# A change to a kernel

A Trainium2 kernel in raw Bass. Each change is traced through the code before it is run; then its result is given, and at the end why.

## The inputs

From the reference program:

~~~python
D_MODEL = 1024
BATCH = 1
SEQ = 512
DEPTH = 1
DEC_BATCH = 8
DEC_SEQ = 4
PAST_LEN = 4096
PAGE_SIZE = 128
W_MIX = 512
N_BRANCH = 4
RG_BLOCKS = 8
RG_BLOCK = W_MIX // RG_BLOCKS
RG_CONV = 4
RG_C = 8.0
CONF_CONV = 31
POOL_WINDOWS = (2, 4, 8, 16)
POOL_GROUPS = len(POOL_WINDOWS)
POOL_GW = W_MIX // POOL_GROUPS
POOL_BUF = max(POOL_WINDOWS) - 1
SC_CONV = 3
D_FF = -(-8 * D_MODEL // (3 * 256)) * 256
IN_COLS = 8 * W_MIX + N_BRANCH * D_MODEL
ALPHA = (2 * DEPTH) ** 0.25
BETA = (8 * DEPTH) ** -0.25
LN_EPS = 1e-5
kernel_name = "hybrid_rglru_conformer_pool_shortconv_decode_step"
~~~

The reference program's inputs, by name, type and shape:

~~~text
x_prompt: float32 [1, 512, 1024]
x_sample: float32 [8, 4, 1024]
state_rglru_h: float32 [1, 8, 512]
state_rglru_conv: float32 [1, 8, 3, 512]
state_conformer_conv: float32 [1, 8, 30, 512]
state_pool: float32 [1, 8, 15, 512]
state_shortconv: float32 [1, 8, 2, 512]
w_in: float32 [1, 1024, 8192]
rg_conv_w: float32 [1, 4, 512]
rg_conv_b: float32 [1, 512]
rg_w_a: float32 [1, 8, 64, 64]
rg_b_a: float32 [1, 512]
rg_w_x: float32 [1, 8, 64, 64]
rg_b_x: float32 [1, 512]
rg_lambda: float32 [1, 512]
cf_conv_w: float32 [1, 31, 512]
cf_conv_b: float32 [1, 512]
cf_ln_g: float32 [1, 512]
cf_ln_b: float32 [1, 512]
pool_w: float32 [1, 4, 128, 128]
pool_scale: float32 [1, 512]
sc_conv_w: float32 [1, 3, 512]
w_branch: float32 [1, 4, 512, 1024]
w_out: float32 [1, 1024, 1024]
ln1_g: float32 [1, 1024]
ln1_b: float32 [1, 1024]
w_ff_gate: float32 [1, 1024, 2816]
w_ff_up: float32 [1, 1024, 2816]
w_ff_down: float32 [1, 2816, 1024]
ln2_g: float32 [1, 1024]
ln2_b: float32 [1, 1024]
~~~

## The kernel

This version passes the check below. Parts that the changes do not touch are left out, as marked.

~~~python
from contextlib import ExitStack
import concourse.bass as bass
from concourse import mybir
F32 = mybir.dt.float32
F32R = mybir.dt.float32r
ALU = mybir.AluOpType
ACT = mybir.ActivationFunctionType
ds = bass.ds
P = 128
D = 1024
W = 512
SEQ = 512
B, T = 8, 4
NT = SEQ + B * T
HALF = NT // 2
FF = 2816
KD, KW, KF = D // P, W // P, FF // P
RING = 4
RG_TAPS, CF_TAPS, SC_TAPS, POOL_BUF = 4, 31, 3, 15
ALPHA = 2.0 ** 0.25
EPS = 1e-5
A_X, A_GATE, B_VAL, B_GATE, C_IN, D_B, D_C, D_H = range(8)
IN_ORDER = (B_VAL, B_GATE, D_C, D_H, D_B, C_IN, A_X, A_GATE)
GATE_COL = 8 * W
BRANCH_ORDER = (3, 2, 0, 1)
U_MIX = KW * 8
U_OUT = U_MIX + 4 * 2 * KD
U_FF = U_OUT + KD
U_DOWN = U_FF + 2 * KF
# ... lines 30 to 33 left out
V_RGB, V_BA, V_BX, V_LAM = V_RGW + 4, V_RGW + 5, V_RGW + 6, V_RGW + 7
V_CFW = V_RGW + 8
V_CFB = V_CFW + CF_TAPS
V_CFG, V_CFLB, V_PSC = V_CFB + 1, V_CFB + 2, V_CFB + 3
# ... lines 38 to 42 left out
        self.eng, self.sem, self.base, self.local = eng, sem, 0, 0
        self.start = 0
    def link(self, ins):
        ins.then_inc(self.sem, 1)
        self.local += 1
        return self.base + self.local
    def after(self, value):
        self.eng.wait_ge(self.sem, value)
    def enter(self, i, per):
        self.start += self.local if isinstance(self.base, int) else 0
        self.base, self.local, self.per = i * per + self.start, 0, per
# ... lines 54 to 56 left out
        self.base, self.local = self.start, 0
    def flush(self):
        self.start += self.local
        self.base, self.local = self.start, 0
def build(nc, i_, o_):
    with ExitStack() as ctx:
        def sem(name):
            return ctx.enter_context(nc.semaphore(name))
        CH = NT * 4
        base = (nc.sbuf_base + 63) // 64 * 64
        top = [base]
# ... lines 68 to 74 stand in the diff
            name_of[0] = name
            return nc.alloc_sbuf_tensor_at(name, shape, dt, offset=offset)
        def new(name, shape, dt):
            n = 4
            for s in shape[1:]:
                n *= s
            name_of[0] = name
            return at(name, shape, dt, take(n))
        x_hi = new("x_hi", [P, KD, NT], F32R)
# ... lines 84 to 87 left out
        at_f = take(KD * CH)
        at_s = take(4 * CH)
# ... lines 90 to 101 stand in the diff
        S = [at(f"scr{j}", [P, NT], F32, at_s + j * CH) for j in range(4)]
        y = [new(f"y{j}", [P, 2 * KW, NT], F32R) for j in range(3)]
        xc = new("xc", [P, KW, NT], F32)
        agate = new("agate", [P, KW, NT], F32)
# ... lines 106 to 124 stand in the diff
        igate = at("igate", [P, KW, NT], F32, at_y + KW * CH)
        h_rows = at("h_rows", [1 + B, W], F32, at_u + 4 * CH)
# ... lines 127 to 134 stand in the diff
        misc_tok = at("misc_tok", [M_ROWS, W], F32, at_i + 4 * D)
        conf_tok = at("conf_tok", [120, 2, W], F32, at_i + 4 * D + 4 * W)
# ... lines 137 to 140 left out
        PAD_A, PAD_B, PAD_C, PAD_D = RG_TAPS - 1, CF_TAPS - 1, POOL_BUF, SC_TAPS - 1
# ... lines 142 to 149 left out
        ax_pad = pad("ax_pad", padded(PAD_A))
        glu_pad = pad("glu_pad", padded(PAD_B))
        cin_pad = pad("cin_pad", padded(PAD_C))
        dch_pad = pad("dch_pad", padded(PAD_D))
        b_val, b_sig, d_b, d_c = (pad(n, NT) for n in ("b_val", "b_sig", "d_b", "d_c"))
        acc = [pad(f"acc{j}", padded(PAD_C)) for j in range(2)]
        main = ctx.enter_context(nc.psum_tensor("main", [P, 4, 512], F32))
        aux = ctx.enter_context(nc.psum_tensor("aux", [P, 4, 512], F32))
        def slot(s):
            return main[:, 2 * s:2 * s + 2, 0:HALF]
        def aslot(s):
            return aux[:, 2 * s:2 * s + 2, 0:HALF]
        def halves(ap):
            return ap.rearrange("p (h n) -> p h n", h=2)
        def steps(ap):
            return ap.rearrange("p (b t) -> p b t", b=B)
        def pr(buf, w, first, n=SEQ):
            return buf[:, first:first + n]
        def sa(buf, w, first, n=T, b0=0, b1=B):
            return steps(buf[:, w + SEQ:w + SEQ + B * (w + T)])[:, b0:b1, first:first + n]
# ... lines 170 to 182 left out
        unit_done = sem("unit_done")
        tile_out = [sem("tile_out0"), sem("tile_out1")]
        glu_made, db_used, cin_used, ax_used = map(
            sem, ("glu_made", "db_used", "cin_used", "ax_used"))
        tails_taken, tails_out, tails_stored = sem("tails_taken"), sem("tails_out"), sem("tails_stored")
# ... lines 188 to 190 left out
        yd_ready = sem("yd_ready")
        side_done, side_out = sem("side_done"), sem("side_out")
        yc_ready, sqrt_ready = sem("yc_ready"), sem("sqrt_ready")
        yc_split = sem("yc_split")
        ya_ready, yb_ready = sem("ya_ready"), sem("yb_ready")
        h_turned, h_copied = sem("h_turned"), sem("h_copied")
        bsq_ready, bvar_ready, bstd_ready, bnorm_ready, bsig_ready = map(
            sem, ("bsq_ready", "bvar_ready", "bstd_ready", "bnorm_ready", "bsig_ready"))
        merged_ready = sem("merged_ready")
        r_ready, rsq_ready, stat_done = sem("r_ready"), sem("rsq_ready"), sem("stat_done")
        var_ready, std_ready = sem("var_ready"), sem("std_ready")
# ... lines 202 to 209 stand in the diff
        w_out = i_["w_out"].rearrange("a (k p) n -> p (a k) n", p=P)
        w_g = i_["w_ff_gate"].rearrange("a (k p) n -> p (a k) n", p=P)
# ... lines 212 to 215 left out
        o_x = o_["y_prompt"].rearrange("a (j p) d -> p (a j) d", p=P)
        o_s = o_["y_sample"].rearrange("b t d -> (b t) d")
        def rows2(ap):
            return ap.rearrange("a b w -> (a b) w")
# ... lines 220 to 223 left out
        def _(sp):
            nc.disable_value_cache = True
            def unit(u, s, src):
                if not (isinstance(u, int) and u < RING):
                    sp.wait_ge(w_lo_ready, u - (RING - 1))
                sp.dma_start(raw[s][:, 0:src.shape[1], :], src).then_inc(raw_landed[s], 16)
# ... lines 230 to 252 left out
            for q, n in enumerate(BRANCH_ORDER):
                with sp.Fori(1, KD // 2 + 1) as i_1:
                    i = i_1 - 1
                    for mm in range(2):
                        u = i * 4 + (U_MIX + 16 * q + 2 * mm)
                        unit(u, 2 * mm, w_in[:, :, ds(i * (2 * P) + (GATE_COL + D * n + P * mm), P)])
                        unit(u + 1, 2 * mm + 1, w_br[:, n * KW:(n + 1) * KW, ds(i * (2 * P) + P * mm, P)])
            with sp.Fori(1, KD // RING + 1) as i_1:
                i = i_1 - 1
                for m in range(RING):
                    unit(i * RING + (U_OUT + m), m, w_out[:, :, ds(i * (RING * P) + m * P, P)])
            with sp.Fori(1, KF // 2 + 1) as i_1:
                i = i_1 - 1
                for mm in range(2):
# ... lines 267 to 272 stand in the diff
                    k = 0
                    for part, n in enumerate(DOWN_SPLIT):
                        j = 3 * m + part
                        unit(i * 12 + (U_DOWN + j), j % RING, w_d[:, k:k + n, ds(i * (4 * P) + m * P, P)])
                        k += n
# ... lines 278 to 291 stand in the diff
        def _(pool):
            pool.memset(ident[:, :], 0.0).then_inc(consts, 1)
            pool.wait_ge(consts, 1)
            pool.affine_select(out=ident[:, :], in_=ident[:, :], compare_op=ALU.not_equal, fill=1.0,
                               base=0, pattern=[[-1, P]], channel_multiplier=1).then_inc(ident_ready, 1)
            pool.memset(sm_raw[:, :, :], 0.0).then_inc(sm_zeroed, 1)
            pool.memset(ones[:, :], 1.0).then_inc(consts, 1)
            pool.memset(glu_pad[:, 0:PAD_B], 0.0).then_inc(glu_made, 1)
            pool.memset(dch_pad[:, 0:PAD_D], 0.0)
# ... lines 301 to 306 stand in the diff
                window = 2 << c
                for j in range(c):
# ... lines 309 to 312 left out
            pool.memset(d_b[:, 0:1], 0.0).then_inc(db_used, 1)
# ... lines 314 to 332 left out
            for k in range(KD):
                pool.wait_ge(x1_hi_ready, k + 1)
                pool.tensor_tensor(x_lo[:, k, :], merged[:, k, :], x_hi[:, k, :].bitcast(F32),
                                   ALU.subtract).then_inc(x1_lo_ready, 1)
            with pool.Fori(0, 2 * KF // RING) as i:
                for u in range(RING):
                    lo(i * RING + (U_FF + u), u, 8)
# ... lines 340 to 345 stand in the diff
            def hi(u, s):
                act.wait_ge(raw_landed[s], (u // RING) * 16 + 16 if isinstance(u, int) else u_quot(u, s))
                act.activation(w_hi[s][:, :, :], raw[s][:, :, :], ACT.Copy).then_inc(w_hi_ready, 1)
# ... lines 349 to 380 left out
            for g in range(2):
                act.wait_ge(turned, KD + 3 + g)
                act.activation(confT[:, 2 * g:2 * g + 2, :],
                               main[:, 2 + g, 0:480].rearrange("p (c n) -> p c n", c=2), ACT.Copy)\
                   .then_inc(conf_ready if g == 0 else tile_out[1], 1)
# ... lines 386 to 388 left out
            for u in range(1, RING):
                hi(u, u)
            act.wait_ge(lam_ready, 1)
# ... lines 392 to 431 stand in the diff
                act.activation(st_p[:, :], aux[0:30, 1, 0:4 * P], ACT.Copy)
                act.activation(st_ax[:, :], aux[0:24, 2, 0:P], ACT.Copy)
                act.activation(st_sc[:, :], aux[0:16, 2, P:2 * P], ACT.Copy).then_inc(tails_out, 1)
                act.wait_ge(tails_out, c + 2)
                cols = ds(c * P, P)
                for dst, r0, r1, src in (
                        ("sample_cf", 0, 120, st_s[:, 0:P]), ("sample_cf", 120, 240, st_s[:, P:2 * P]),
                        ("sample_pool", 0, 120, st_s[:, 2 * P:3 * P]),
                        ("prompt_rgc", 0, 3, st_p[27:30, 0:P]), ("prompt_cf", 0, 30, st_p[:, P:2 * P]),
                        ("prompt_pool", 0, 15, st_p[15:30, 2 * P:3 * P]),
# ... lines 442 to 448 stand in the diff
                hi(u + RING, s)
# ... lines 450 to 466 stand in the diff
                                       scale=miscT[:, c, V_PSC:V_PSC + 1]).then_inc(side_out, 1)
                        act.wait_ge(side_out, c + 1)
                        act.activation(Y_C[:, c, :], pool_t[:, c, :], ACT.Copy).then_inc(yc_ready, 1)
                    for c in range(KW):
                        act.wait_ge(side_done, KW + 2 * c + 1)
# ... lines 472 to 476 left out
                        act.activation(halves(igate[:, c, :]), aslot(1), ACT.Sigmoid,
                                       bias=miscT[:, c, V_BX:V_BX + 1]).then_inc(side_out, 1)
                        act.wait_ge(side_out, KW + 2 * c + 1)
                        own.link(act.activation(th[:, c, :], rgate[:, :], ACT.Tanh,
                                                scale=spv[:, 7, c:c + 1]))
                    act.wait_ge(act_own, KW)
                    act.wait_ge(yc_split, KW)
# ... lines 484 to 497 stand in the diff
                act.activation(S[m % 2][:, :], merged[:, m, :], ACT.Square).then_inc(rsq_ready, 1)
            def layer_norm_tail(j):
                act.wait_ge(var_ready, j + 1)
                act.activation(S[3][:, :], S[3][:, :], ACT.Sqrt).then_inc(std_ready, 1)
                for k in range(KD):
                    act.wait_ge(norm_ready, j * KD + k + 1)
                    act.activation(merged[:, k, :], merged[:, k, :], ACT.Identity,
                                   scale=lnT[:, 16 * j + k:16 * j + k + 1],
                                   bias=lnT[:, 16 * j + 8 + k:16 * j + 9 + k]).then_inc(affine_ready, 1)
                    if j == 0:
                        act.wait_ge(affine_ready, k + 1)
                        act.activation(x_hi[:, k, :], merged[:, k, :], ACT.Copy).then_inc(x1_hi_ready, 1)
# ... lines 510 to 513 left out
            with act.Fori(0, KF // 2) as i:
                for mm in range(2):
                    u = i * 4 + (U_FF + 2 * mm)
                    act.wait_ge(unit_done, u + 1)
                    act.activation(halves(S[mm][:, :]), slot(0), ACT.Silu).then_inc(tile_out[0], 1)
                    hi(u + RING, 2 * mm)
# ... lines 520 to 537 stand in the diff
                n = len(pairs)
                for k, (wh, wl, xh, xl) in enumerate(pairs):
# ... lines 540 to 544 left out
            def unit(u, s, xs, ps_slot, first=True, last=True, n0=0, ready=None):
                pe.wait_ge(w_lo_ready, u + 1)
                n = len(xs)
                for k, (xh, xl) in enumerate(xs):
                    if ready:
                        pe.wait_ge(ready, k + 1)
                    for j, (w, x) in enumerate(((w_lo, xh), (w_hi, xl), (w_hi, xh))):
                        for h in range(2):
                            mm = pe.matmul(slot(ps_slot)[:, h, :], w[s][:, k, :],
                                           x[:, h * HALF:(h + 1) * HALF],
                                           start=(first and k == 0 and j == 0),
                                           stop=(last and k == n - 1 and j == 2))
                mm.then_inc(unit_done, 1)
# ... lines 558 to 593 left out
            pe.wait_ge(misc_ready, 1)
# ... lines 595 to 605 stand in the diff
                                              (dch_pad, PAD_D))):
                    pe.transpose(aux[0:30, 1, j * P:j * P + P], buf[:, w + SEQ - 30:w + SEQ], ident[:, :])
                pe.wait_ge(rows_packed, c + 1)
                for j in range(3):
                    pe.transpose(aux[0:120, 0, j * P:j * P + P], packed[:, 120 * j:120 * j + 120], ident[:, :])
# ... lines 611 to 616 stand in the diff
                if q == 1:
                    pe.wait_ge(sm_lo_ready, 1)
                    for j in range(3 * KW):
                        if j < KW:
                            c, t, src = j, 2 * KW + j, Y_C
                        else:
                            c = (j - KW) // 2
                            t, src = ((j - KW) % 2) * KW + c, Y_A
                        if j >= 2:
# ... lines 626 to 658 stand in the diff
                    for h in range(2):
# ... lines 660 to 671 stand in the diff
            pe.wait_ge(tile_out[0], U_FF // 2 + 1)
            unit(U_FF, 0, x_in, 0, ready=x1_lo_ready)
            pe.wait_ge(tile_out[1], U_FF // 2 + 1)
            unit(U_FF + 1, 1, x_in, 1)
            with pe.Fori(0, KF // 2 - 1) as i:
                for j in range(2):
                    t2_ = i * 2 + (U_FF // 2 + 2 + j)
                    pe.wait_ge(tile_out[0], t2_)
                    unit(i * 4 + (U_FF + 2 + 2 * j), (2 + 2 * j) % RING, x_in, 0)
                    pe.wait_ge(tile_out[1], t2_)
                    unit(i * 4 + (U_FF + 3 + 2 * j), (3 + 2 * j) % RING, x_in, 1)
            pe.wait_ge(tile_out[0], U_DOWN // 2)
# ... lines 684 to 689 stand in the diff
                k = 0
                for part, n in enumerate(DOWN_SPLIT):
                    u = U_DOWN + 3 * m + part
                    if m == 0 and part == 2:
                        pe.wait_ge(hid_lo_ready, KF)
                    unit(u, u % RING, [(h_hi[:, k + j, :], h_lo[:, k + j, :]) for j in range(n)], m % 2,
# ... lines 696 to 718 stand in the diff
            link, after = ch.link, ch.after
# ... lines 720 to 856 left out
            def product(q, i, mm):
                u = i * 4 + (U_MIX + 16 * q + 2 * mm)
                ve.wait_ge(tile_out[0], i * 2 + ((U_MIX + 16 * q) // 2 + mm + 2))
                ve.wait_ge(unit_done, u + 2)
                m = i * 2 + mm
                if q == 0:
                    ve.tensor_tensor(halves(merged[:, m, :]), slot(1), halves(sig[mm][:, :]), ALU.mult)\
                      .then_inc(tile_out[1], 1)
                    return
                ve.tensor_tensor(halves(prod[:, :]), slot(1), halves(sig[mm][:, :]), ALU.mult)\
                  .then_inc(tile_out[1], 1)
                ve.wait_ge(tile_out[1], i * 2 + ((U_MIX + 16 * q) // 2 + mm + 2))
                v = link(ve.tensor_tensor(merged[:, m, :], merged[:, m, :], prod[:, :], ALU.add))
                after(v)
                if q == 3:
                    split(merged[:, m, :], Y_C[:, m, :], Y_A[:, m, :]).then_inc(merged_ready, 1)
            def recurrence(c):
# ... lines 874 to 888 left out
                link(ve.tensor_copy(h_last[:, c, 1:1 + B],
                                    steps(s_x[:, SEQ:NT])[:, :, T - 1:T].rearrange("p b o -> p (b o)")))
# ... lines 891 to 950 stand in the diff
                    after(link(ve.tensor_tensor(merged[:, k, :], merged[:, k, :], S[2][:, :], ALU.subtract)))
# ... lines 952 to 958 stand in the diff
            with ve.Fori(0, KF // 2) as i:
                for mm in range(2):
                    f = i * 2 + mm
                    ve.wait_ge(tile_out[0], i * 2 + (U_FF // 2 + mm + 2))
                    ve.wait_ge(unit_done, i * 4 + (U_FF + 2 * mm + 2))
                    ve.tensor_tensor(halves(S[2 + mm][:, :]), slot(1), halves(S[mm][:, :]), ALU.mult)\
                      .then_inc(tile_out[1], 1)
                    ve.wait_ge(tile_out[1], i * 2 + (U_FF // 2 + mm + 2))
                    ve.wait_ge(hid_hi_ready, f + 1)
# ... lines 968 to 979 stand in the diff
PER_B = 4
# ... lines 981 to 989 left out
def kernel(**inputs):
# ... lines 991 to 994 left out
    arrays, ins, outs = {}, {}, {}
# ... lines 996 to 998 left out
        ins[name] = nc.dram_tensor(f"in_{name}", a.shape, mybir.dt.from_np(a.dtype), kind="ExternalInput").ap()
    for name, shape in _OUTS:
        outs[name] = nc.dram_tensor(f"out_{name}", shape, F32, kind="ExternalOutput").ap()
# ... lines 1002 to 1004 left out
~~~

## The check

Each version is built for the chip and then run in the instruction-level simulator with its race detector on. The run must end, and the outputs must be finite and agree with the reference within bounds. A version can fail by a data race, a semaphore race, a deadlock, NaN or inf, wrong values, a read of memory that it has not written, or a refusal by the build. The simulator fills memory that was never written with NaN and refuses most reads of bytes that still belong to an earlier tile.

## Change 1, to the kernel above

~~~diff
--- before.py
+++ after.py
@@ -68,7 +68,7 @@
         def take(nbytes):
             at = top[0]
             top[0] += (nbytes + 31) // 32 * 32
-            assert top[0] <= nc.sbuf_usable_end, (name_of[0], top[0])
+            assert top[0] <= nc.sbuf_usable_end, (name_of[0], top[0], nc.sbuf_usable_end)
             return at
         name_of = [""]
         def at(name, shape, dt, offset):
@@ -90,12 +90,16 @@
         ident = new("ident", [P, P], F32)
         ones = new("ones", [P, P], F32)
         miscT = new("miscT", [P, KW, M_ROWS], F32)
+        at_v = top[0]
         confT = new("confT", [P, KW, B * 30], F32)
         poolT = new("poolT", [P, KW, B * POOL_BUF], F32)
         lnT = new("lnT", [P, 32], F32)
         inv_count = new("inv_count", [P, KW, POOL_BUF], F32)
         widen = new("widen", [P, KW, 4], F32)
         spv = new("spv", [P, 8, KW], F32)
+        bn = new("bn", [P, SEQ // P + 1, KD, 6], F32)
+        bn_mv = new("bn_mv", [P, SEQ // P + 1, 2], F32)
+        bn_rs = new("bn_rs", [P, SEQ // P + 1, 2], F32)
         h_last = new("h_last", [P, KW, 1 + B], F32)
         at_r = top[0]
         merged = at("merged", [P, KD, NT], F32, at_f)
@@ -106,19 +110,23 @@
         bconv = new("bconv", [P, KW, NT], F32)
         sm_hi = new("sm_hi", [P, 12, P], F32R)
         sm_lo = new("sm_lo", [P, 12, P], F32R)
-        at_st = take(4 * 128 * 10 )
-        at_u = take(6 * CH)
+        at_sig = take(2 * CH)
+        at_u = take(5 * CH)
+        at_st = at_u + 4 * 400
         st_s = at("st_s", [120, 3 * P], F32, at_st)
         st_p = at("st_p", [30, 4 * P], F32, at_st + 4 * 3 * P)
         st_ax = at("st_ax", [24, P], F32, at_st + 4 * 7 * P)
         st_sc = at("st_sc", [16, P], F32, at_st + 4 * 8 * P)
-        sig = [at(f"sig{j}", [P, NT], F32, at_st + j * CH) for j in range(2)]
+        sig = [at(f"sig{j}", [P, NT], F32, at_sig + j * CH) for j in range(2)]
         sq_th = at("sq_th", [P, KW, NT], F32, at_u)
         pool_t = at("pool_t", [P, KW, NT], F32, at_u)
-        bsq = at("bsq", [P, KW, NT], F32, at_u)
+        bsq = at("bsq", [P, KW, NT], F32, at_s)
+        at_sm = at_r + 6 * KW * CH + 3 * KW * CH
+        b_mean, b_std, b_tmp = (at(n, [P, NT], F32, at_sm + j * CH)
+                                for j, n in enumerate(("b_mean", "b_std", "b_tmp")))
         packed = at("packed", [P, 400], F32, at_u)
         rgate = at("rgate", [P, NT], F32, at_u + 4 * CH)
-        prod = at("prod", [P, NT], F32, at_u + 5 * CH)
+        prod = at("prod", [P, NT], F32, at_sm + 3 * CH)
         Y_D, Y_C, Y_A = y
         at_y = at_r
         th = at("th", [P, KW, NT], F32, at_y)
@@ -127,8 +135,13 @@
         h_hi = at("h_hi", [P, KF, NT], F32R, at_r)
         h_lo = at("h_lo", [P, KF, NT], F32R, at_r + KF * CH)
         assert at_r + 2 * KF * CH <= nc.sbuf_usable_end
-        y_tok = at("y_tok", [P, SEQ // P, D], F32, at_r)
-        ys_tok = at("ys_tok", [B * T, D], F32, at_r + SEQ // P * D * 4)
+        NTILE = SEQ // P
+        r_tok = at("r_tok", [P, NTILE, D], F32, at_f)
+        at_t = at_r + 2 * KF * CH
+        rs_tok = at("rs_tok", [B * T, D], F32, at_t)
+        g_row = at("g_row", [P, D], F32, at_t + 4 * D)
+        b_row = at("b_row", [P, D], F32, at_v)
+        assert 4 * D <= 4 * KW * B * (30 + POOL_BUF) and at_t + 8 * D <= nc.sbuf_usable_end
         x_tok = at("x_tok", [P, SEQ // P, D], F32, at_y)
         at_i = at_y + SEQ // P * D * 4
         xs_tok = at("xs_tok", [B * T, D], F32, at_i)
@@ -202,8 +215,10 @@
         norm_ready, affine_ready, x1_hi_ready, x1_lo_ready = map(
             sem, ("norm_ready", "affine_ready", "x1_hi_ready", "x1_lo_ready"))
         hid_hi_ready, hid_lo_ready = map(sem, ("hid_hi_ready", "hid_lo_ready"))
-        y_turned, y_copied = sem("y_turned"), sem("y_copied")
-        ys_turned, ys_copied = sem("ys_turned"), sem("ys_copied")
+        rows_turned, rows_out = sem("rows_turned"), sem("rows_out")
+        row_vecs, bn_zero = sem("row_vecs"), sem("bn_zero")
+        bn_var, bn_std, bn_scale = sem("bn_var"), sem("bn_std"), sem("bn_scale")
+        row_normed, rows_ready, pool_rows = sem("row_normed"), sem("rows_ready"), sem("pool_rows")
         stored = sem("stored")
         w_in = i_["w_in"].rearrange("a (k p) n -> p (a k) n", p=P)
         w_br = i_["w_branch"].rearrange("a b (k p) n -> p (a b k) n", p=P)
@@ -267,6 +282,8 @@
                     u = i * 4 + (U_FF + 2 * mm)
                     unit(u, 2 * mm, w_g[:, :, ds(i * (2 * P) + P * mm, P)])
                     unit(u + 1, 2 * mm + 1, w_u[:, :, ds(i * (2 * P) + P * mm, P)])
+            for dst, name in ((g_row, "ln2_g"), (b_row, "ln2_b")):
+                sp.dma_start(dst[:, :], i_[name].to_broadcast([P, D])).then_inc(row_vecs, 16)
             with sp.Fori(1, KD // 4 + 1) as i_1:
                 i = i_1 - 1
                 for m in range(4):
@@ -278,14 +295,13 @@
             sp.wait_ge(h_copied, 1)
             sp.dma_start(rows2(o_["prompt_h"]), h_rows[0:1, :]).then_inc(stored, 16)
             sp.dma_start(rows2(o_["sample_h"]), h_rows[1:1 + B, :]).then_inc(stored, 16)
-            for g in range(2):
-                sp.wait_ge(y_copied, 4 * (g + 1))
-                sp.wait_ge(ys_copied, g + 1)
-                sp.dma_start(o_x[:, :, g * 512:g * 512 + 512], y_tok[:, :, g * 512:g * 512 + 512])\
-                  .then_inc(stored, 16)
-                sp.dma_start(o_s[:, g * 512:g * 512 + 512], ys_tok[:, g * 512:g * 512 + 512])\
-                  .then_inc(stored, 16)
-            sp.wait_ge(stored, 16 * 6)
+            for n, (rdy, cnt, dst, src) in enumerate((
+                    (rows_ready, 1, o_x[:, 0, :], r_tok[:, 0, :]), (rows_ready, 2, o_x[:, 1, :], r_tok[:, 1, :]),
+                    (pool_rows, 2, o_x[:, 3, :], r_tok[:, 3, :]), (rows_ready, 3, o_x[:, 2, :], r_tok[:, 2, :]),
+                    (rows_ready, 4, o_s, rs_tok[:, :]))):
+                sp.wait_ge(rdy, cnt)
+                sp.dma_start(dst, src).then_inc(stored, 16)
+            sp.wait_ge(stored, 16 * 7)
             sp.wait_ge(tails_stored, 1 + 9 * 16 * KW)
             nc.disable_value_cache = False
         @block.gpsimd
@@ -301,6 +317,7 @@
             pool.memset(cin_pad[:, 0:PAD_C], 0.0).then_inc(cin_used, 1)
             pool.memset(ax_pad[:, 0:PAD_A], 0.0).then_inc(ax_used, 1)
             pool.memset(st_s[:, :], 0.0).then_inc(tails_stored, 1)
+            pool.memset(bn_mv[:, :, :], 1.0).then_inc(bn_zero, 1)
             pool.memset(widen[:, :, :], 0.0).then_inc(consts, 1)
             pool.wait_ge(consts, 3)
             for c in range(KW):
@@ -340,6 +357,11 @@
             with pool.Fori(0, KD // 4) as i:
                 for j in range(12):
                     lo(i * 12 + (U_DOWN + j), j % RING, DOWN_SPLIT[j % 3])
+            pool.wait_ge(row_vecs, 32)
+            pool.wait_ge(row_normed, 1)
+            pool.tensor_tensor(r_tok[:, 3, :], r_tok[:, 3, :], g_row[:, :], ALU.mult).then_inc(pool_rows, 1)
+            pool.wait_ge(pool_rows, 1)
+            pool.tensor_tensor(r_tok[:, 3, :], r_tok[:, 3, :], b_row[:, :], ALU.add).then_inc(pool_rows, 1)
         @block.scalar
         def _(act):
             own = Chain(act, act_own)
@@ -392,40 +414,42 @@
             act.activation(spv[:, 1, :], spv[:, 0, :], ACT.Exp).then_inc(z_ready, 1)
             act.wait_ge(sm_landed, 5 * 16)
             act.activation(sm_hi[:, :, :], sm_raw[:, :, :], ACT.Copy).then_inc(sm_hi_ready, 1)
-            with act.Fori(0, KW) as c:
-                for idx, kind in enumerate(IN_ORDER):
-                    u = c * 8 + idx
-                    act.wait_ge(unit_done, u + 1)
-                    ps = slot(idx % 2)
-                    out_sem = tile_out[idx % 2]
-                    if kind == B_VAL:
-                        act.wait_ge(glu_made, c + 1)
-                        act.activation(halves(b_val[:, :]), ps, ACT.Copy).then_inc(out_sem, 1)
-                    elif kind == B_GATE:
-                        act.activation(halves(b_sig[:, :]), ps, ACT.Sigmoid).then_inc(out_sem, 1)
-                    elif kind == D_C:
-                        act.activation(halves(d_c[:, :]), ps, ACT.Copy).then_inc(out_sem, 1)
-                    elif kind == D_B:
-                        act.wait_ge(db_used, c + 1)
-                        act.activation(halves(d_b[:, :]), ps, ACT.Copy).then_inc(out_sem, 1)
-                    elif kind in (C_IN, A_X):
-                        buf, w, used = ((cin_pad, PAD_C, cin_used) if kind == C_IN
-                                        else (ax_pad, PAD_A, ax_used))
-                        act.wait_ge(used, c + 1)
-                        act.wait_ge(tails_taken, c + 1)
-                        a, b = ps[:, 0, :], ps[:, 1, :]
-                        act.activation(buf[:, w:w + HALF], a, ACT.Copy)
-                        act.activation(buf[:, w + HALF:w + SEQ], b[:, 0:SEQ - HALF], ACT.Copy)
-                        act.activation(sa(buf, w, w), steps(b[:, SEQ - HALF:HALF]), ACT.Copy)\
-                           .then_inc(out_sem, 1)
-                    elif kind == A_GATE:
-                        act.activation(halves(agate[:, c, :]), ps, ACT.Copy).then_inc(out_sem, 1)
-                    hi(u + RING, idx % RING)
+            def in_tile(idx, c):
+                kind = IN_ORDER[idx]
+                u = c * 8 + idx
+                act.wait_ge(unit_done, u + 1)
+                ps = slot(idx % 2)
+                out_sem = tile_out[idx % 2]
+                if kind == B_VAL:
+                    act.wait_ge(glu_made, c + 1)
+                    act.activation(halves(b_val[:, :]), ps, ACT.Copy).then_inc(out_sem, 1)
+                elif kind == B_GATE:
+                    act.activation(halves(b_sig[:, :]), ps, ACT.Sigmoid).then_inc(out_sem, 1)
+                elif kind == D_C:
+                    act.activation(halves(d_c[:, :]), ps, ACT.Copy).then_inc(out_sem, 1)
+                elif kind == D_B:
+                    act.wait_ge(db_used, c + 1)
+                    act.activation(halves(d_b[:, :]), ps, ACT.Copy).then_inc(out_sem, 1)
+                elif kind in (C_IN, A_X):
+                    buf, w, used = ((cin_pad, PAD_C, cin_used) if kind == C_IN
+                                    else (ax_pad, PAD_A, ax_used))
+                    act.wait_ge(used, c + 1)
+                    act.wait_ge(tails_taken, c + 1)
+                    a, b = ps[:, 0, :], ps[:, 1, :]
+                    act.activation(buf[:, w:w + HALF], a, ACT.Copy)
+                    act.activation(buf[:, w + HALF:w + SEQ], b[:, 0:SEQ - HALF], ACT.Copy)
+                    act.activation(sa(buf, w, w), steps(b[:, SEQ - HALF:HALF]), ACT.Copy)\
+                       .then_inc(out_sem, 1)
+                elif kind == A_GATE:
+                    act.activation(halves(agate[:, c, :]), ps, ACT.Copy).then_inc(out_sem, 1)
+                hi(u + RING, idx % RING)
+            def pack_tails(c):
                 act.wait_ge(ax_used, c + 2)
                 for (buf, w, n0, n1) in ((glu_pad, PAD_B, 0, 240), (cin_pad, PAD_C, 240, 360),
                                          (ax_pad, PAD_A, 360, 384), (dch_pad, PAD_D, 384, 400)):
                     ins = act.activation(steps(packed[:, n0:n1]), sa(buf, w, T, w), ACT.Copy)
                 ins.then_inc(rows_packed, 1)
+            def store_tails(c):
                 act.wait_ge(tails_taken, c + 2)
                 act.wait_ge(tails_stored, c * (9 * 16) + 1)
                 act.activation(st_s[:, :], aux[0:120, 0, 0:3 * P], ACT.Copy)
@@ -442,7 +466,17 @@
                         ("prompt_sc", 0, 2, st_p[28:30, 3 * P:4 * P]),
                         ("sample_rgc", 0, 24, st_ax[:, :]), ("sample_sc", 0, 16, st_sc[:, :])):
                     act.dma_start(rows3(o_[dst])[r0:r1, cols], src).then_inc(tails_stored, 16)
-            act.wait_ge(tails_stored, 1 + 9 * 16 * KW)
+            for idx in range(2):
+                in_tile(idx, 0)
+            with act.Fori(0, KW - 1) as c:
+                for idx in range(2, 8):
+                    in_tile(idx, c)
+                in_tile(0, c + 1)
+                pack_tails(c)
+                in_tile(1, c + 1)
+                store_tails(c)
+            for idx in range(2, 8):
+                in_tile(idx, KW - 1)
             def gate(u, s, mm):
                 act.wait_ge(unit_done, u + 1)
                 act.activation(halves(sig[mm][:, :]), slot(0), ACT.Sigmoid).then_inc(tile_out[0], 1)
@@ -450,17 +484,28 @@
             def used(u, s):
                 act.wait_ge(unit_done, u + 1)
                 hi(u + RING, s)
+            def pairs(q, i, tails=False):
+                u = i * 4 + (U_MIX + 16 * q)
+                gate(u, 0, 0)
+                if tails:
+                    pack_tails(KW - 1)
+                used(u + 1, 1)
+                if tails:
+                    store_tails(KW - 1)
+                if q == 2:
+                    act.wait_ge(bnorm_ready, i + 1)
+                    act.activation(S[3][:, :], S[2][:, :], ACT.Sigmoid).then_inc(bsig_ready, 1)
+                gate(u + 2, 2, 1)
+                used(u + 3, 3)
             for q in range(4):
-                with act.Fori(0, KD // 2) as i:
-                    u = i * 4 + (U_MIX + 16 * q)
-                    gate(u, 0, 0)
-                    used(u + 1, 1)
-                    if q == 2:
-                        act.wait_ge(bnorm_ready, i + 1)
-                        act.activation(S[3][:, :], S[2][:, :], ACT.Sigmoid).then_inc(bsig_ready, 1)
-                    gate(u + 2, 2, 1)
-                    used(u + 3, 3)
                 if q == 0:
+                    pairs(0, 0, tails=True)
+                with act.Fori(1 if q == 0 else 0, KD // 2) as i:
+                    pairs(q, i)
+                if q == 0:
+                    act.wait_ge(tails_stored, 1 + 9 * 16 * KW)
+                    act.wait_ge(tile_out[1], (U_MIX + 16) // 2 + 1)
+                    act.activation(bsq[:, :, :], bconv[:, :, :], ACT.Square).then_inc(bsq_ready, 1)
                     for c in range(KW):
                         act.wait_ge(side_done, c + 1)
                         act.activation(halves(pool_t[:, c, :]), aslot(c % 2), ACT.Copy,
@@ -484,14 +529,12 @@
                     act.activation(sq_th[:, :, :], th[:, :, :], ACT.Sqrt, bias=1e-30)
                     act.activation(agate[:, :, :], agate[:, :, :], ACT.Gelu_apprx_tanh)\
                        .then_inc(sqrt_ready, 1)
-                if q == 1:
-                    act.wait_ge(ya_ready, KW)
-                    act.activation(bsq[:, :, :], bconv[:, :, :], ACT.Square).then_inc(bsq_ready, 1)
+                    act.wait_ge(bvar_ready, 1)
+                    act.activation(b_std[:, :], b_std[:, :], ACT.Sqrt).then_inc(bstd_ready, 1)
+                if q == 2:
                     act.wait_ge(h_turned, 1)
                     act.activation(h_rows[:, :], aux[0:1 + B, 0, :], ACT.Copy).then_inc(h_copied, 1)
-                    act.wait_ge(bvar_ready, 1)
-                    act.activation(S[1][:, :], S[1][:, :], ACT.Sqrt).then_inc(bstd_ready, 1)
-            def residual_squares(m, n0):
+            def residual_squares(m, n0=0):
                 act.wait_ge(r_ready, n0 + m + 1)
                 if n0 + m >= 2:
                     act.wait_ge(stat_done, n0 + m - 1)
@@ -520,18 +563,28 @@
                     used(u + 1, 2 * mm + 1)
                     act.wait_ge(tile_out[1], i * 2 + (U_FF // 2 + mm + 2))
                     act.activation(h_hi[:, i * 2 + mm, :], S[2 + mm][:, :], ACT.Copy).then_inc(hid_hi_ready, 1)
+            def rows(m):
+                act.wait_ge(rows_turned, m + 1)
+                act.activation(r_tok[:, :, m * P:m * P + P],
+                               aux[:, m % 2, :].rearrange("p (j n) -> p j n", j=NTILE), ACT.Copy)
+                act.activation(rs_tok[:, m * P:m * P + P], aux[0:B * T, 2 + m % 2, 0:P], ACT.Copy)\
+                   .then_inc(rows_out, 1)
             for m in range(KD):
                 for part in range(3):
                     u = U_DOWN + 3 * m + part
                     if u + RING < U_END:
                         used(u, u % RING)
-                residual_squares(m, KD)
-            layer_norm_tail(1)
-            for k in range(KD):
-                act.wait_ge(y_turned, k + 1)
-                act.activation(y_tok[:, :, k * P:k * P + P],
-                               main[:, k % 4, :].rearrange("p (j n) -> p j n", j=4), ACT.Copy)\
-                   .then_inc(y_copied, 1)
+                if m >= 1:
+                    rows(m - 1)
+            rows(KD - 1)
+            act.wait_ge(bn_var, 1)
+            act.activation(bn_rs[:, :, 0:1], bn_mv[:, :, 1:2], ACT.Sqrt, bias=EPS).then_inc(bn_std, 1)
+            act.wait_ge(bn_scale, 1)
+            for j in (3, 0, 1, 2, 4):
+                n = P if j < NTILE else B * T
+                t = r_tok[:, j, :] if j < NTILE else rs_tok[:, :]
+                act.activation(t, t, ACT.Identity, scale=bn_rs[0:n, j, 0:1], bias=bn_rs[0:n, j, 1:2])\
+                   .then_inc(row_normed, 1)
         @block.tensor
         def _(pe):
             def passes(ps, pairs, last):
@@ -595,11 +648,10 @@
             pe.wait_ge(tails_out, 1)
             pe.transpose(aux[:, 1, 0:P], ident[:, :], ident[:, :]).then_inc(tails_taken, 1)
             x_in = [(x_hi[:, k, :], x_lo[:, k, :]) for k in range(KD)]
-            with pe.Fori(0, KW) as c:
-                for idx in range(8):
-                    u = c * 8 + idx
-                    pe.wait_ge(tile_out[idx % 2], c * 4 + (idx // 2 + 1))
-                    unit(u, idx % RING, x_in, idx % 2)
+            def in_tile(idx, c):
+                pe.wait_ge(tile_out[idx % 2], c * 4 + (idx // 2 + 1))
+                unit(c * 8 + idx, idx % RING, x_in, idx % 2)
+            def turn_tails(c):
                 pe.wait_ge(ax_used, c + 2)
                 pe.wait_ge(tails_out, c + 1)
                 for j, (buf, w) in enumerate(((ax_pad, PAD_A), (glu_pad, PAD_B), (cin_pad, PAD_C),
@@ -611,6 +663,27 @@
                 pe.transpose(aux[0:24, 2, 0:P], packed[:, 360:384], ident[:, :])
                 pe.transpose(aux[0:16, 2, P:2 * P], packed[:, 384:400], ident[:, :])\
                   .then_inc(tails_taken, 1)
+            for idx in range(2):
+                in_tile(idx, 0)
+            with pe.Fori(0, KW - 1) as c:
+                for idx in range(2, 8):
+                    in_tile(idx, c)
+                for idx in range(2):
+                    in_tile(idx, c + 1)
+                turn_tails(c)
+            for idx in range(2, 8):
+                in_tile(idx, KW - 1)
+            def pairs(q, i, xs, branch_ready, tails=False):
+                for mm_ in range(2):
+                    u = i * 4 + (U_MIX + 16 * q + 2 * mm_)
+                    t2_ = i * 2 + ((U_MIX + 16 * q) // 2 + mm_ + 1)
+                    pe.wait_ge(tile_out[0], t2_)
+                    unit(u, 2 * mm_, x_in, 0)
+                    if tails and mm_ == 0:
+                        turn_tails(KW - 1)
+                    pe.wait_ge(tile_out[1], t2_)
+                    pe.wait_ge(branch_ready, KW)
+                    unit(u + 1, 2 * mm_ + 1, xs, 1)
             for q in range(4):
                 yq = (Y_D, Y_C, Y_A, Y_D)[q]
                 xs = [(yq[:, k, :], yq[:, KW + k, :]) for k in range(KW)]
@@ -626,33 +699,24 @@
                             pe.wait_ge(side_out, j - 1)
                         passes(aslot(j % 2), [(sm_hi[:, t, :], sm_lo[:, t, :], src[:, c, :],
                                                src[:, KW + c, :])], True).then_inc(side_done, 1)
-                    pe.wait_ge(yc_split, KW)
-                if q == 2:
-                    pe.wait_ge(ya_ready, KW)
-                    for c in range(KW):
-                        mm = pe.transpose(aux[0:1 + B, 0, c * P:c * P + P], h_last[:, c, :], ident[:, :])
-                    mm.then_inc(h_turned, 1)
                     pe.wait_ge(bsq_ready, 1)
-                    pe.wait_ge(h_copied, 1)
                     for s, src in ((0, bconv), (1, bsq)):
+                        pe.wait_ge(side_out, 3 * KW - 1 + s)
                         for c in range(KW):
                             for h in range(2):
                                 mm = pe.matmul(aslot(s)[:, h, :], ones[:, :],
                                                src[:, c, h * HALF:(h + 1) * HALF],
                                                start=(c == 0), stop=(c == KW - 1))
                         mm.then_inc(side_done, 1)
+                if q == 3:
+                    for c in range(KW):
+                        mm = pe.transpose(aux[0:1 + B, 0, c * P:c * P + P], h_last[:, c, :], ident[:, :])
+                    mm.then_inc(h_turned, 1)
+                branch_ready = (yd_ready, yc_split, ya_ready, yb_ready)[q]
                 if q == 0:
-                    pe.wait_ge(yd_ready, KW)
-                if q == 3:
-                    pe.wait_ge(yb_ready, KW)
-                with pe.Fori(0, KD // 2) as i:
-                    for mm_ in range(2):
-                        u = i * 4 + (U_MIX + 16 * q + 2 * mm_)
-                        t2_ = i * 2 + ((U_MIX + 16 * q) // 2 + mm_ + 1)
-                        pe.wait_ge(tile_out[0], t2_)
-                        unit(u, 2 * mm_, x_in, 0)
-                        pe.wait_ge(tile_out[1], t2_)
-                        unit(u + 1, 2 * mm_ + 1, xs, 1)
+                    pairs(0, 0, xs, branch_ready, tails=True)
+                with pe.Fori(1 if q == 0 else 0, KD // 2) as i:
+                    pairs(q, i, xs, branch_ready)
             def sums(m, n0):
                 pe.wait_ge(rsq_ready, n0 + m + 1)
                 for s, src in ((0, merged[:, m, :]), (1, S[m % 2][:, :])):
@@ -660,12 +724,11 @@
                         mm = pe.matmul(aslot(s)[:, h, :], ones[:, :], src[:, h * HALF:(h + 1) * HALF],
                                        start=(m == 0), stop=(m == KD - 1))
                 mm.then_inc(stat_done, 1)
-            pe.wait_ge(merged_ready, KD)
             xs = [(Y_C[:, k, :], Y_A[:, k, :]) for k in range(KD)]
             for m in range(KD):
                 u = U_OUT + m
                 pe.wait_ge(tile_out[m % 2], u // 2 + 1)
-                unit(u, u % RING, xs, m % 2)
+                unit(u, u % RING, xs, m % 2, ready=merged_ready if m == 0 else None)
                 if m >= 1:
                     sums(m - 1, 0)
             sums(KD - 1, 0)
@@ -684,6 +747,14 @@
             unit(U_DOWN - 2, 2, x_in, 0)
             pe.wait_ge(tile_out[1], U_DOWN // 2)
             unit(U_DOWN - 1, 3, x_in, 1)
+            def turn_rows(m):
+                pe.wait_ge(r_ready, KD + m + 1)
+                if m >= 2:
+                    pe.wait_ge(rows_out, m - 1)
+                r = S[m % 2]
+                for j in range(NTILE):
+                    pe.transpose(aux[:, m % 2, j * P:j * P + P], r[:, j * P:j * P + P], ident[:, :])
+                pe.transpose(aux[0:B * T, 2 + m % 2, 0:P], r[:, SEQ:NT], ident[:, :]).then_inc(rows_turned, 1)
             pe.wait_ge(hid_lo_ready, KF - 1)
             for m in range(KD):
                 pe.wait_ge(tile_out[m % 2], U_DOWN // 2 + m // 2 + 1)
@@ -696,23 +767,8 @@
                          first=(part == 0), last=(part == 2))
                     k += n
                 if m >= 1:
-                    sums(m - 1, KD)
-            sums(KD - 1, KD)
-            for k in range(KD):
-                pe.wait_ge(affine_ready, KD + k + 1)
-                if k == 0:
-                    pe.wait_ge(tile_out[0], U_DOWN // 2 + KD // 2 + 1)
-                    pe.wait_ge(tile_out[1], U_DOWN // 2 + KD // 2 + 1)
-                if k >= 4:
-                    pe.wait_ge(y_copied, k - 3)
-                for j in range(SEQ // P):
-                    mm = pe.transpose(main[:, k % 4, j * P:j * P + P], merged[:, k, j * P:j * P + P],
-                                      ident[:, :])
-                mm.then_inc(y_turned, 1)
-                mm = pe.transpose(aux[0:32, k // 4, (k % 4) * P:(k % 4) * P + P], merged[:, k, SEQ:NT],
-                                  ident[:, :])
-                if k % 4 == 3:
-                    mm.then_inc(ys_turned, 1)
+                    turn_rows(m - 1)
+            turn_rows(KD - 1)
         @block.vector
         def _(ve):
             ch = Chain(ve, dve)
@@ -891,60 +947,56 @@
                 after(link(ve.tensor_tensor(s_b[:, :], s_x[:, :], agate[:, c, :], ALU.mult)))
                 split(s_b[:, :], Y_A[:, c, :], Y_A[:, c + KW, :]).then_inc(ya_ready, 1)
                 ve.wait_ge(ya_ready, c + 1)
-            def statistics(n, mean, var, sem_out):
+            def statistics(n, mean, var, prod2, sem_out):
                 link(ve.tensor_scalar(halves(mean[:, :]), aslot(0), 1.0 / n, None, ALU.mult))
                 after(ch.base + ch.local)
                 after(link(ve.tensor_tensor(prod2[:, :], mean[:, :], mean[:, :], ALU.mult)))
                 after(link(ve.scalar_tensor_tensor(halves(var[:, :]), aslot(1), 1.0 / n, halves(prod2[:, :]),
                                                    ALU.mult, ALU.subtract)))
                 ve.tensor_scalar(var[:, :], var[:, :], 0.0, EPS, ALU.max, ALU.add).then_inc(sem_out, 1)
-            prod2 = S[3]
             for q in range(4):
+                if q == 0:
+                    ve.wait_ge(tails_taken, KW + 1)
                 if q == 1:
                     for c in range(KW):
                         ve.wait_ge(yc_ready, c + 1)
                         ve.tensor_tensor(Y_C[:, c + KW, :], pool_t[:, c, :], Y_C[:, c, :].bitcast(F32),
                                          ALU.subtract).then_inc(yc_split, 1)
+                    ve.wait_ge(side_done, 3 * KW + 2)
+                    statistics(W, b_mean, b_std, b_tmp, bvar_ready)
                 if q == 2:
-                    ve.wait_ge(side_done, 3 * KW + 2)
-                    statistics(W, S[0], S[1], bvar_ready)
                     ve.wait_ge(bstd_ready, 1)
-                    after(link(ve.reciprocal(S[1][:, :], S[1][:, :])))
+                    after(link(ve.reciprocal(b_std[:, :], b_std[:, :])))
                 ch.flush()
                 with ve.Fori(0, KD // 2) as i:
                     ch.enter(i, (0, 2 + PER_REC, 2 + PER_B, 4)[q])
                     if q == 2:
                         t = bconv[:, i, :]
-                        after(link(ve.tensor_tensor(t, t, S[0][:, :], ALU.subtract)))
-                        after(link(ve.tensor_tensor(t, t, S[1][:, :], ALU.mult)))
+                        after(link(ve.tensor_tensor(t, t, b_mean[:, :], ALU.subtract)))
+                        after(link(ve.tensor_tensor(t, t, b_std[:, :], ALU.mult)))
                         ve.tensor_scalar(S[2][:, :], t, vec(i, V_CFG), vec(i, V_CFLB), ALU.mult, ALU.add)\
                           .then_inc(bnorm_ready, 1)
                     product(q, i, 0)
-                    product(q, i, 1)
                     if q == 1:
                         ve.wait_ge(sqrt_ready, 1)
                         recurrence(i)
+                    product(q, i, 1)
                     if q == 2:
                         ve.wait_ge(bsig_ready, i + 1)
                         after(link(ve.tensor_tensor(bconv[:, i, :], S[2][:, :], S[3][:, :], ALU.mult)))
                         split(bconv[:, i, :], Y_D[:, i, :], Y_D[:, i + KW, :]).then_inc(yb_ready, 1)
                 ch.leave(KD // 2)
-            def residual(m, u_done, t_val, n0):
+            def residual(m, u_done, t_val, n0, out):
                 ve.wait_ge(unit_done, u_done)
                 ve.scalar_tensor_tensor(halves(S[2][:, :]), halves(x_lo[:, m, :].bitcast(F32)), ALPHA,
                                         slot(m % 2), ALU.mult, ALU.add).then_inc(tile_out[m % 2], 1)
                 ve.wait_ge(tile_out[m % 2], t_val)
-                ve.scalar_tensor_tensor(merged[:, m, :], x_hi[:, m, :].bitcast(F32), ALPHA, S[2][:, :],
+                ve.scalar_tensor_tensor(out, x_hi[:, m, :].bitcast(F32), ALPHA, S[2][:, :],
                                         ALU.mult, ALU.add).then_inc(r_ready, 1)
                 ve.wait_ge(r_ready, n0 + m + 1)
             def layer_norm(j):
                 ve.wait_ge(stat_done, KD * (j + 1))
-                link(ve.tensor_scalar(halves(S[2][:, :]), aslot(0), 1.0 / D, None, ALU.mult))
-                after(ch.base + ch.local)
-                after(link(ve.tensor_tensor(S[1][:, :], S[2][:, :], S[2][:, :], ALU.mult)))
-                after(link(ve.scalar_tensor_tensor(halves(S[3][:, :]), aslot(1), 1.0 / D, halves(S[1][:, :]),
-                                                   ALU.mult, ALU.subtract)))
-                ve.tensor_scalar(S[3][:, :], S[3][:, :], 0.0, EPS, ALU.max, ALU.add).then_inc(var_ready, 1)
+                statistics(D, S[2], S[3], S[1], var_ready)
                 ve.wait_ge(std_ready, j + 1)
                 after(link(ve.reciprocal(S[3][:, :], S[3][:, :])))
                 for k in range(KD):
@@ -952,7 +1004,7 @@
                     ve.tensor_tensor(merged[:, k, :], merged[:, k, :], S[3][:, :], ALU.mult)\
                       .then_inc(norm_ready, 1)
             for m in range(KD):
-                residual(m, U_OUT + m + 1, (U_OUT + m) // 2 + 2, 0)
+                residual(m, U_OUT + m + 1, (U_OUT + m) // 2 + 2, 0, merged[:, m, :])
             layer_norm(0)
             ve.wait_ge(norm_ready, KD)
             ch.flush()
@@ -968,12 +1020,36 @@
                     ve.tensor_tensor(h_lo[:, f, :], S[2 + mm][:, :], h_hi[:, f, :].bitcast(F32), ALU.subtract)\
                       .then_inc(hid_lo_ready, 1)
                     ve.wait_ge(hid_lo_ready, f + 1)
+            def row_statistics(m):
+                ve.wait_ge(rows_out, m + 1)
+                for j in range(NTILE):
+                    link(ve.bn_stats(bn[:, j, m, :], r_tok[:, j, m * P:m * P + P]))
+                link(ve.bn_stats(bn[0:B * T, NTILE, m, :], rs_tok[:, m * P:m * P + P]))
             for m in range(KD):
-                residual(m, U_DOWN + 3 * m + 3, U_DOWN // 2 + m // 2 + 2, KD)
-            layer_norm(1)
-            for g in range(2):
-                ve.wait_ge(ys_turned, g + 1)
-                ve.tensor_copy(ys_tok[:, g * 512:g * 512 + 512], aux[0:32, g, :]).then_inc(ys_copied, 1)
+                if m >= 2:
+                    ve.wait_ge(rows_turned, m - 1)
+                residual(m, U_DOWN + 3 * m + 3, U_DOWN // 2 + m // 2 + 2, KD, S[m % 2][:, :])
+                if m >= 1:
+                    row_statistics(m - 1)
+            row_statistics(KD - 1)
+            after(ch.base + ch.local)
+            ve.wait_ge(bn_zero, 1)
+            for j in range(NTILE):
+                ins = ve.bn_aggr(bn_mv[:, j, :], bn[:, j, :, :].rearrange("p k s -> p (k s)"))
+                link(ins)
+            ve.bn_aggr(bn_mv[0:B * T, NTILE, :], bn[0:B * T, NTILE, :, :].rearrange("p k s -> p (k s)"))\
+              .then_inc(bn_var, 1)
+            ve.wait_ge(bn_std, 1)
+            after(link(ve.reciprocal(bn_rs[:, :, 0:1], bn_rs[:, :, 0:1])))
+            ve.scalar_tensor_tensor(bn_rs[:, :, 1:2], bn_mv[:, :, 0:1], -1.0, bn_rs[:, :, 0:1],
+                                    ALU.mult, ALU.mult).then_inc(bn_scale, 1)
+            ve.wait_ge(row_vecs, 32)
+            for n, j in enumerate((0, 1, 2, 4)):
+                q = P if j < NTILE else B * T
+                t = r_tok[:, j, :] if j < NTILE else rs_tok[:, :]
+                ve.wait_ge(row_normed, n + 2)
+                after(link(ve.tensor_tensor(t, t, g_row[0:q, :], ALU.mult)))
+                ve.tensor_tensor(t, t, b_row[0:q, :], ALU.add).then_inc(rows_ready, 1)
 N_SMALL = 21
 PER_IN = 98
 PER_REC = 14
~~~

### Trace

1. Hunks, in order.
- `take`: a longer assert message only.
- Small buffers: `at_v`, `bn`, `bn_mv` and `bn_rs` are added.
- Scratch: `at_st = take(5120)` becomes `at_sig = take(2 * CH)`. `at_u` shrinks from 6 to 5 CH. `st_*` move into `at_u`, `bsq` to `at_s`, `prod` and `b_mean/b_std/b_tmp` over `sm_hi/sm_lo`.
- Tail buffers: `r_tok` at `at_f`, `rs_tok` and `g_row` at `at_t`, `b_row` at `at_v`.
- Semaphores: `y_*` and `ys_*` go; `rows_*`, `row_vecs`, `bn_*`, `pool_rows` arrive.
- sp: two broadcast loads before the down units; output stores are reordered.
- Pool: `bn_mv` memset and the last two operations on row tile 3.
- ACT: input loop rotated by two tiles; tails split into pack and store; `bsq`, the b_std root and the h copy moved; row evacuation added.
- PE: matching rotation, statistics moved to q==1, h transposes to q==3, `turn_rows`.
- Vector: statistics in `b_*`, `row_statistics`, row normalisation.

2. Layout first, since almost everything was re-based. CH = 544*4 = 2176, a multiple of 32. From `at_r`: three `y` take 24 CH; `xc`, `agate`, `bconv` take 12 CH, so `sm_hi` starts at 36 CH = 78336. This agrees with `at_sm = at_r + 6 * KW * CH + 3 * KW * CH`. `sm_hi` and `sm_lo` are 6144 each, ending at 90624 = `at_sig`. Adding 4352 gives `at_u` = 94976, ending at 105856.

3. `at_t = at_r + 2 * KF * CH` = 44*2176 = 95744, which is `at_u` + 768. In the old layout `at_u` was 90624+5120 = 95744, exactly where `h_lo` ends; the new one is 768 lower. So, relative to `at_u`: `h_lo` reaches 768, `rs_tok` is 768..4864, `g_row` is 4864..8960.

4. Who else owns 4864..8960? `h_rows` is outside the hunks and still reads `at_u + 4 * CH`: 8704..10752 on partitions 0..8. Does it overlap `g_row`? Yes, at 8704..8960: 256 bytes, 64 floats. These are `h_rows` columns 0..63 and `g_row` columns 960..1023. Lifetimes decide whether it matters.

5. `h_rows` is written by ACT after the q==2 pairs: `act.wait_ge(h_turned, 1)`, then the copy with `h_copied`. PE makes `h_turned` at the top of q==3. It is read on sp only after the down loop: `sp.wait_ge(h_copied, 1)`, then the stores of `prompt_h` and `sample_h`.

6. `g_row` is loaded by sp before the down loop: `sp.dma_start(dst[:, :], i_[name].to_broadcast([P, D]))`. With U_MIX=32, U_OUT=96, U_FF=104, U_DOWN=148, the last FF unit is 147 and its issue waits `w_lo_ready` >= 144. Those units require ACT's hi copies, which follow the h copy in ACT's program. So the load comes after the h values were written, and before they are stored. It destroys columns 0..63 of rows 0..8.

7. Is the load at least ordered with the h store? Between them sp waits `w_lo_ready` for the 24 down units and `h_copied`. `row_vecs` is awaited only by Pool and Vector at the end. ACT's `raw_landed` waits concern other DMAs. The Trainium skill's DMA page states that two DMAs through the same engine or queue are not ordered, and that a reader must wait for the writer's full completion semaphore. No wait on `row_vecs` precedes the h store, so a DMA write and a DMA read of the same 256 bytes per partition likely stand unordered. Even if it lands in the likely order, the stored h state holds `ln2_g` values.

8. Other scratch. `st_*` occupy 1600..6208 of `at_u`, after `packed` (1600 bytes). `pool_t` covers them at the end of q==0, after `act.wait_ge(tails_stored, 1 + 9 * 16 * KW)`, and PE's last tail transposes of `packed` precede that through `tails_taken`. Ordered.

9. `bsq` over S: ACT squares after `tile_out[1]` reaches (32+16)//2+1 = 25, so Vector has passed the q==0 products, and `ve.wait_ge(tails_taken, KW + 1)` stands earlier. PE reads `bsq` before `side_done` 3*KW+2 = 14, and Vector waits for 14 before the recurrence scratch. `b_mean` and `prod` overwrite `sm_hi/sm_lo` only after that same wait, which follows all twelve side passes. No conflict here.

10. `aux` for h at q==3: PE has passed `ya_ready` in q==2, which Vector raises after the statistics read bank 0. The evacuation is therefore done.

11. `b_row` covers 4096 of the 5760 bytes of `confT` plus `poolT`, whose readers belong to the input phase, long before unit 147. `r_tok` over `at_f` takes 16384 of KD*CH = 17408 bytes; `merged` there is last needed by the first norm's `x_hi/x_lo` copies, before FF.

12. Row tail: `turn_rows(m)` uses `aux` banks m%2 and 2+m%2. From m=2 PE waits `rows_out` >= m-1, so m=2 needs tile 0 evacuated. Vector writes `S[m % 2]` from m=2 after `rows_turned` >= m-1. Both rings close. `bn_mv` is set to 1.0, so the unused rows of tile 4 give finite roots, and the reciprocal covers them. `row_normed` order is 3,0,1,2,4: Pool waits 1, Vector waits 2..5. Stores count 2+5 = 7 = `16 * 7`.

13. No cycle appears. The remaining question, a constant bias of EPS on Sqrt, resembles the printed `bias=1e-30`; nothing printed shows a refusal.

14. Weighing: the overlap of `g_row` and `h_rows` is certain on every schedule, from the sizes. The pair of DMA accesses, likely unordered, should be reported while running, ahead of the comparison of `prompt_h` and `sample_h`, which would fail too. The forecast is a data race, with wrong values as the alternative if the detector counts one queue as ordered.

Verdict before the run: it fails with a data race (chance of passing: 7 in 100).

### Result

The version read memory that it had not written, or went out of bounds.

~~~text
RuntimeError: Attempt to read data for sbuf tensor h_rows_106 (id: 63) accessed memory that's potentially conflicting with
  - g_row_111 (line 76, 
~~~

## Trying a fix

Steps 4 to 6 found it: the message's h_rows is the tile at `at_u + 4 * CH`, and g_row, placed through line 76, owns its first 256 bytes. The message is cut after that. h_rows needs bytes above g_row until its stores.

~~~diff
--- before.py
+++ after.py
@@ -112,5 +112,5 @@
         sm_lo = new("sm_lo", [P, 12, P], F32R)
         at_sig = take(2 * CH)
-        at_u = take(5 * CH)
+        at_u = take(5 * CH + 128)
         at_st = at_u + 4 * 400
         st_s = at("st_s", [120, 3 * P], F32, at_st)
@@ -132,5 +132,4 @@
         th = at("th", [P, KW, NT], F32, at_y)
         igate = at("igate", [P, KW, NT], F32, at_y + KW * CH)
-        h_rows = at("h_rows", [1 + B, W], F32, at_u + 4 * CH)
         h_hi = at("h_hi", [P, KF, NT], F32R, at_r)
         h_lo = at("h_lo", [P, KF, NT], F32R, at_r + KF * CH)
@@ -142,5 +141,6 @@
         g_row = at("g_row", [P, D], F32, at_t + 4 * D)
         b_row = at("b_row", [P, D], F32, at_v)
-        assert 4 * D <= 4 * KW * B * (30 + POOL_BUF) and at_t + 8 * D <= nc.sbuf_usable_end
+        h_rows = at("h_rows", [1 + B, W], F32, at_t + 8 * D)
+        assert 4 * D <= 4 * KW * B * (30 + POOL_BUF) and at_t + 8 * D + 4 * W <= top[0]
         x_tok = at("x_tok", [P, SEQ // P, D], F32, at_y)
         at_i = at_y + SEQ // P * D * 4
~~~

h_rows now occupies 8960..11008 relative to `at_u`, above g_row's end at 8960 and within the extended take. Even with 1088 bytes of new small buffers and the added 128, the printed allocations stay below the old layout's top. rgate, which shares bytes, is dead by the h copy. The remaining risk is the row tail: the printed h_rows failure may have stopped the run before its statistics and stores were judged. Chance of passing: 83 in 100.

The patched version passed the check.

The pass confirms that the row tail, named as the remaining risk, meets this check; the patched version was not run on a chip. The patch cures the fault: `h_rows` now starts at 8960, where `g_row` ends. It gives up only that overlap, takes 128 more bytes at `at_u`, and undoes nothing else of the change. No single hunk is proven alone, nor is the new `assert` tested by a failing layout.

## Why change 1 failed

The deciding rule is that most reads of bytes that still belong to another tile are refused; it comes from the stated check and the message. Before the change no `g_row` existed, and the old `prod` at `at_u + 5 * CH` began past the end of `h_rows`, so no printed buffer took the bytes between the h copy and the late stores.

A chip would be harmed (not run): where the load lands before the h stores read, columns 0..63 of `prompt_h` and `sample_h` carry `ln2_g` values.

The trace in hindsight. Steps 2 to 6 found the fault, and their numbers recount correctly. Step 14 went wrong. It said the pair "should be reported while running, ahead of the comparison", taking it as unordered from step 7.

The check also refuses most reads of bytes that hold another tensor's data. That possibility was never weighed, although step 6 had already established "after the h values were written, and before they are stored". That order points to a refused read.

Between the load and the h stores sp also issues 24 down units, each waiting on `w_lo_ready`, so the load had likely landed by then. The absence of a `row_vecs` wait in step 7 is real, but it does not by itself leave the pair unordered, and no output shows a race report.

In the patched version the two tiles share no byte, so the h stores need no wait on `row_vecs`.

To carry over. When a buffer is placed by hand over a region of another name, add up both byte ranges and list each late read of the older name. If the newer write lands before that read, this checker can refuse the read as another tensor's bytes even where a missing wait also suggests a race.
